# A change to a kernel

A Trainium2 kernel in raw Bass. Each change is traced through the code before it is run; then its result is given, and at the end why.

## The inputs

From the reference program:

~~~python
D_MODEL = 1024
BATCH = 1
SEQ = 128
DEPTH = 2
DEC_BATCH = 1
DEC_SEQ = 512
PAST_LEN = 128
GRID_W = 64
HEAD_DIM = 64
A_HEADS = 8
A_KV_HEADS = 2
B_HEADS = 8
NA_ROWS = 8
NA_COLS = 16
Q_BLOCK = 128
ROPE_THETA = 10000.0
D_INNER = 2 * D_MODEL
SSD_HEAD_DIM = 64
SSD_HEADS = D_INNER // SSD_HEAD_DIM
SSD_GROUPS = 4
SSD_STATE = 128
SSD_CONV = 5
SSD_CHUNK = 128
D_FF = 2816
N_MOD = 9
N_ATTN_LAYERS = (DEPTH + 1) // 2
N_SSD_LAYERS = DEPTH // 2
EPS = 1e-6
A_Q = A_HEADS * HEAD_DIM
A_KV = A_KV_HEADS * HEAD_DIM
B_W = B_HEADS * HEAD_DIM
ATTN_IN = A_Q + 2 * A_KV + 3 * B_W
ATTN_OUT = A_Q + B_W
SSD_BC = SSD_GROUPS * SSD_STATE
SSD_CONV_DIM = D_INNER + 2 * SSD_BC
SSD_IN = D_INNER + SSD_CONV_DIM + 2 * SSD_HEADS
kernel_name = "hybrid_flow_gqa_natten_ssd_macaron"
~~~

The reference program's inputs, by name, type and shape:

~~~text
x_prompt: float32 [1, 128, 1024]
x_sample: float32 [1, 512, 1024]
cache_attn_k: float32 [1, 1, 128, 2, 64]
cache_attn_v: float32 [1, 1, 128, 2, 64]
cache_na_k: float32 [1, 1, 128, 8, 64]
cache_na_v: float32 [1, 1, 128, 8, 64]
state_ssd_fwd: float32 [1, 1, 32, 64, 128]
state_ssd_bwd: float32 [1, 1, 32, 64, 128]
c: float32 [1, 1024]
c_ctx: float32 [1024]
w_mod: float32 [2, 1024, 9216]
b_mod: float32 [2, 9216]
norm_pre: float32 [2, 3, 1024]
norm_post: float32 [2, 3, 1024]
ffn_w_gate: float32 [2, 2, 1024, 2816]
ffn_w_up: float32 [2, 2, 1024, 2816]
ffn_w_down: float32 [2, 2, 2816, 1024]
attn_w_in: float32 [1, 1024, 2304]
attn_w_out: float32 [1, 1024, 1024]
attn_q_norm: float32 [1, 64]
attn_k_norm: float32 [1, 64]
na_rpb: float32 [1, 8, 15, 31]
ssd_w_in: float32 [1, 1024, 5184]
ssd_conv_w: float32 [1, 5, 3072]
ssd_conv_b: float32 [1, 3072]
ssd_dt_bias: float32 [1, 64]
ssd_a_log: float32 [1, 2, 32]
ssd_d: float32 [1, 32]
ssd_norm: float32 [1, 2048]
ssd_w_out: float32 [1, 2048, 1024]
~~~

## The kernel

This version passes the check below. Parts that the changes do not touch are left out, as marked.

~~~python
import concourse.bass as bass
from concourse import mybir
from contextlib import ExitStack
import numpy as np
F32 = mybir.dt.float32
F32R = mybir.dt.float32r
ACT = mybir.ActivationFunctionType
ALU = mybir.AluOpType
AXX = mybir.AxisListType.X
D = 1024
KD = D // 128
CTX, LAT = 128, 512
T = CTX + LAT
# ... lines 14 to 23 left out
BLK = T // 128
ZT, XT, BCT = 16, 16, 8
# ... lines 26 to 39 left out
def phases_of(s):
# ... lines 41 to 48 left out
    return [Phase("sz", s, AHEAD, KD, "F", "sz", freer="act"), Phase("sdt", s, 1, KD, "M", "sdt"),
            Phase("szB", s, ZT - AHEAD, KD, "M", "sz", AHEAD, freer="act"), Phase("sx", s, XT + BCT, KD, "M", "sx"),
            Phase("soutA", s, KD, KD, "M", "soutA"),
            Phase("soutB", s, KD, KD, "L", "soutB")]
def units_of(phases):
    units = []
    for p in phases:
# ... lines 56 to 63 left out
        else:
            order = [*range(XT, p.N), *range(XT)] if p.name == "sx" else range(p.N)
# ... lines 66 to 75 left out
        u.before = [tenant[b] for b in u.banks if b in tenant]
# ... lines 77 to 99 left out
GROUPS, GH = 4, 8
LATE = (4, 3, 2)
PREPASS = [(j, g) for g in range(GROUPS) for j in LATE]
ITEMS = [(j, g) for j in range(BLK) for g in range(GROUPS)]
STATES = [(j, g, 1) for j, g in PREPASS] + [(j, g, w) for j, g in ITEMS for w in ((0, 1) if j == 0 else (0,) if j < BLK - 1 else ())]
# ... lines 105 to 123 left out
        job.before = []
# ... lines 125 to 130 left out
def build(nc, d, subs):
# ... lines 132 to 147 left out
    with ctx:
# ... lines 149 to 190 left out
        vt = at("vt", [128, BLK, 128], 55296)
# ... lines 192 to 206 left out
        xs = at("xs", [128, XT + BCT, T], 0)
# ... lines 208 to 212 left out
        dtt = at("dtt", [128, BLK, 64], 83968)
        da = at("da", [128, BLK, 64], 85248)
        wdt = at("wdt", [128, 2, BLK, 32], 86528)
        cd = at("cd", [128, BLK, 64], 87808)
        dtr = at("dtr", [128, T], 89088)
        cw = at("cw", [128, 24, 6], 91648)
        svec = at("svec", [128, 2 * XT + 64 + 1], 92224)
        dvec, gvec, arow, dtb = svec[:, 0:XT], svec[:, XT:2 * XT], svec[:, 32:96], svec[:, 96:97]
# ... lines 221 to 226 left out
        ec = at("ec", [128, 2, BLK, 32], 89088)
        lndt = at("lndt", [128, BLK, 64], 90368)
        cols_a = mflat[:, 0:1280].rearrange("p (j r) -> p j r", j=BLK)
        cols_d = nbuf[:, T:3 * T].rearrange("p (j r) -> p j r", j=BLK)
# ... lines 231 to 252 left out
        P = ctx.enter_context(nc.psum_tensor("P", [128, 8, 512], F32))
# ... lines 254 to 347 left out
        cb_done = sem("cb_done")
        xw_done = sem("xw_done")
        s_sum = sem("s_sum")
        s_done = sem("s_done")
# ... lines 352 to 354 left out
        m_done = sem("m_done")
# ... lines 356 to 380 left out
        def chunk(j):
            return slice(128 * j, 128 * j + 128)
# ... lines 383 to 393 left out
        def y_bank(i):
            return 7 if ITEMS[i][0] == BLK - 1 and i % 2 else 6
# ... lines 396 to 434 left out
        def _(sp):
# ... lines 436 to 484 left out
            def ssd_states(p):
# ... lines 486 to 491 left out
                for i, (j, g) in enumerate(ITEMS):
                    if i >= 2:
                        sp.wait_ge(y_done, i - 1)
                    sp.dma_start(zin[:, i % 2, :, :], d["zspill"][4 * g:4 * g + 4][:, :, chunk(j)].rearrange("f p t -> p f t")).then_inc(z_back[i % 2], 16)
                    if 1 <= i <= GROUPS:
                        for w in range(2):
                            k = 2 * (i - 1) + w
                            sp.wait_ge(s_done, len(PREPASS) + k + 1)
                            sp.dma_start(d["s_ctx"][w][:, 512 * (i - 1):512 * i], so[:, k % 4, :]).then_inc(st_out[k % 4], 16)
                sp.wait_ge(y_done, len(ITEMS))
# ... lines 502 to 528 left out
        def _(pool):
# ... lines 530 to 537 left out
            def blocks(j, t):
                n = 2 * j + t
                if n == 0:
                    pool.wait_ge(rows_done, 2)
                    pool.wait_ge(unit_done, by_name["soutA", 4].u0)
                    pool.wait_ge(xs_done, XT + BCT + 2)
                if n >= 2:
                    pool.wait_ge(seg_done, 2 * (GROUPS * (j - 1) + 2 * t + 2))
                G.tensor_tensor(rk[t].rearrange("p (h l) -> p h l", h=GH), bc_mid(rk_rows[:, t, chunk(j)], GH), bc_last(hmask, 128),
# ... lines 547 to 551 left out
            def offs(i):
                pool.wait_ge(offm_done, i - GROUPS + 1)
                G.tensor_tensor(toff[:, i % 2, 0:512], toff[:, i % 2, 0:512], toff[:, i % 2, 512:1024], ALU.add).then_inc(off_sum, 1)
            def squares(i):
                j, g = ITEMS[i]
# ... lines 557 to 559 left out
                if g == 0:
                    G.tensor_tensor(ssq[:, chunk(j)], sq4[:, 0:128], sq4[:, 128:256], ALU.add).then_inc(g_add, 1)
                else:
# ... lines 563 to 565 left out
                    G.tensor_tensor(ssq[:, chunk(j)], ssq[:, chunk(j)], sq4[:, 0:128], ALU.add).then_inc(g_add, 1)
            def scan():
                blocks(0, 0)
                blocks(0, 1)
                for i in range(-1, len(ITEMS)):
                    nxt = i + 1
                    if nxt < len(ITEMS):
                        both(nxt, 0)
                        if ITEMS[nxt][0]:
# ... lines 575 to 578 left out
                    if nxt < len(ITEMS):
                        j, g = ITEMS[nxt]
                        if g % 2 and j + 1 < BLK:
                            blocks(j + 1, g // 2)
                squares(len(ITEMS) - 1)
# ... lines 584 to 607 left out
        def _(act):
# ... lines 609 to 735 left out
                load_bias(1)
                for i in range(len(jobs) + 1):
                    if i and jobs[i - 1].kind != "gl":
                        shares(jobs[i - 1])
                    if i < len(jobs):
                        exps(jobs[i])
                        if jobs[i].kind == "nl" and jobs[i].b == 3 and jobs[i].t < 2:
                            load_bias(jobs[i].t + 2)
                    if i:
                        turn(jobs[i - 1])
            def convolved(u):
                q, n = u.u - u.p.u0, u.n
                b = q % 2
                if n == 20:
                    for i in range(4):
                        act.wait_ge(z_out[i], 16 * len(z_units[i::4]))
                act.wait_ge(conv_done, q + 3)
                nc.scalar.activation(xs[:, n, 0:CTX], cv[:, b, 0:CTX], ACT.Silu)
                nc.scalar.activation(xs[:, n, CTX:T], cv[:, b, CTX + 4:T + 4], ACT.Silu).then_inc(xs_done, 1)
            def decays(m):
                A = nc.scalar.activation
                if m == 0:
                    act.wait_ge(sp_dve, 1)
                    A(ex[0:64, :], neg[0:64, :], ACT.Exp).then_inc(sp_act, 1)
                    act.wait_ge(sp_dve, 2)
                    A(sp_ln[0:64, :], up[0:64, :], ACT.Ln).then_inc(sp_act, 1)
                    act.wait_ge(ssd_in, 64)
                    A(arow, arow, ACT.Exp).then_inc(sp_act, 1)
                    nc.scalar.copy(identr, ident)
                    nc.scalar.copy(tmaskr, tmask)
                if m == 2:
                    act.wait_ge(dt_floor, 1)
                    A(lndt[:, :, :], lndt[:, :, :], ACT.Ln).then_inc(ln_done, 1)
                if m == 3:
                    act.wait_ge(dec_sum, 1)
                    A(wdt[:, :, :, :], P[:, 6, 0:320].rearrange("p (w j h) -> p w j h", w=2, j=BLK), ACT.Exp).then_inc(dec_exp, 1)
                    A(cd[:, :, :], P[:, 7, 0:320].rearrange("p (j h) -> p j h", j=BLK), ACT.Exp).then_inc(dec_exp, 1)
                if m == 4:
                    act.wait_ge(dec_sum, 2)
                    A(ec[:, :, :, :], P[:, 6, 0:320].rearrange("p (w j h) -> p w j h", w=2, j=BLK), ACT.Exp).then_inc(dec_exp, 1)
                if m in (5, 6):
                    act.wait_ge(rows_sum, m - 4)
                    if m == 6:
                        act.wait_ge(rows_done, 1)
                    nc.scalar.copy(hi_rows.bitcast(F32R), flat(3)[:, 0:T]).then_inc(rows_hi, 1)
            def scan():
                A = nc.scalar.activation
                act.wait_ge(xs_done, XT + BCT + 2)
                for g in range(GROUPS):
                    act.wait_ge(b_tr, g + 1)
                    if g:
                        act.wait_ge(s_sum, len(LATE) * g)
                    nc.scalar.copy(btok[:, 0:128 * len(LATE)], P[:, 5, 0:128 * len(LATE)]).then_inc(b_cp, 1)
                def tokens_of(j):
                    act.wait_ge(b_tr, GROUPS + j + 1)
                    act.wait_ge(s_sum, sum(1 for x in STATES[len(PREPASS):] if x[0] < j) + len(PREPASS))
                    nc.scalar.copy(btok[:, :], P[:, 7, :]).then_inc(b_cp, 1)
                def exps(i, hf):
                    act.wait_ge(seg_done, 2 * i + hf + 1)
                    if i >= 2:
                        act.wait_ge(diag_done, i - 1)
                    A(em[:, i % 2, 512 * hf:512 * hf + 512], P[:, 0, :], ACT.Exp).then_inc(e_done, 1)
                    if i or hf:
                        act.wait_ge(em_add, 2 * i + hf)
                    A(eb, P[:, 1, :], ACT.Exp).then_inc(e_done, 1)
                def square_y(i):
                    j, g = ITEMS[i]
                    act.wait_ge(y_done, i + 1)
                    if i:
                        act.wait_ge(g_add, i)
                    nc.scalar.square(sq4[:, :].rearrange("p (q l) -> p q l", q=4), xs[:, 4 * g:4 * g + 4, chunk(j)]).then_inc(g_sq, 1)
                for i in range(-1, len(ITEMS)):
                    nxt = i + 1
                    if nxt < len(ITEMS):
                        act.wait_ge(x_tr, len(PREPASS) + nxt + 1)
                        if nxt >= 2:
                            act.wait_ge(diag_done, nxt - 1)
                            act.wait_ge(xw_done, max(n for n, x in enumerate(STATES) if n >= len(PREPASS) and x[0:2] <= ITEMS[nxt - 2]) + 1)
                        nc.scalar.copy(xtok[:, nxt % 2, :], P[:, 2, :]).then_inc(x_cp, 1)
                        exps(nxt, 0)
# ... lines 816 to 824 stand in the diff
                    nc.scalar.copy((xh if f < KD else yh)[:, f % KD, :], xs[:, f, :]).then_inc(y_high, 1)
                for f in range(KD):
                    high_y(f)
                square_y(len(ITEMS) - 1)
                for f in range(KD, ZT):
                    high_y(f)
            for c in range(2):
                for q in range(2):
                    act.wait_ge(cond_spread, 2 * c + q + 1)
                    nc.scalar.activation(sc[c][:, 512 * q:512 * q + 512], P[:, 2 * c + q, :], ACT.Silu).then_inc(silu_c, 1)
                if c == 0:
                    act.wait_ge(cols_in, 16)
                    nc.scalar.activation(cond_cols[:, :, :], cond_cols[:, :, :], ACT.Silu).then_inc(cols_silu, 1)
            for h in range(2):
                act.wait_ge(x_in[h], 16)
                for k in range(KD):
                    square(PRE, 0, h, k)
            root(PRE, 0, 0)
            root(PRE, 0, 1)
            high(units[0])
            for q in range(2):
                act.wait_ge(scale_sum, 1)
                nc.scalar.copy(scale_rows[0:2, 512 * q:512 * q + 512], P[0:2, 4 + q, :]).then_inc(scale_cp, 1)
            high(units[1])
            for k in range(KD):
                shifted(0, 0, k)
                if k == KD - 3:
                    high(units[2])
            for u in units:
                p, s = u.p, u.p.s
                if 2 < u.u + 2 < len(units):
                    high(units[u.u + 2])
                where, i = u.place
                if p.name == "ain" and not where:
                    prepare(i - AHEAD)
                if where == "L0" and i:
                    post_square(s, 0, units[p.u0 + i - 1], i - 1)
                    post_factor(s, i - 1)
                if where == "L1":
                    window0(s, i, (p.name, s))
                if where == "F0" and not s and i in FIRST_NORMED:
                    shifted(0, 1, FIRST_NORMED[i])
                if where == "F0" and s:
                    last = phases_of(s - 1)[-1].name
                    window1(s, i, (last, s - 1))
                if s == 2 and p.name == "guA" and u.u == p.u0 + 2 * AHEAD:
                    act.wait_ge(sc_in, 32)
                    for c in range(2):
                        nc.scalar.activation(sc[c][:, :], sc[c][:, :], ACT.Silu).then_inc(silu_c, 1)
                if p.name in ("guA", "guB") and u.n % 2 == 0:
                    if u.event >= 2:
                        act.wait_ge(hh_done, u.event - 1)
                    act.wait_ge(unit_done, u.u + 1)
                    nc.scalar.activation(tokens(sg[:, u.event % 2, :], u), acc(u), ACT.Silu).then_inc(sg_done, 1)
                elif p.name == "sx":
                    q, n = u.u - p.u0, u.n
                    b = q % 2
                    act.wait_ge(unit_done, u.u + 1)
                    act.wait_ge(conv_done, q + 1)
                    nc.scalar.copy(pad[:, b, 2:2 + CTX], acc(u)[:, 0, 0:CTX])
                    nc.scalar.copy(pad[:, b, CTX + 6:C + 6], acc(u)[:, 0, CTX:C])
                    nc.scalar.copy(pad[:, b, C + 6:T + 6], acc(u)[:, 1, :]).then_inc(pad_done, 1)
                    if q:
                        convolved(units[u.u - 1])
                    if u.u == p.u1 - 1:
                        convolved(u)
                elif p.name in ("sz", "szB"):
                    if p.name == "szB":
                        decays(u.n)
                    i, n = z_units.index(u), p.w0 + u.n
                    if i >= 4:
                        act.wait_ge(z_out[i % 4], 16 * (i // 4))
                    act.wait_ge(ssd_in, 64)
                    act.wait_ge(unit_done, u.u + 1)
                    z = tokens(zb[:, i % 4, :], u)
                    nc.scalar.activation(z, acc(u), ACT.Silu).then_inc(freed["act"], len(u.hs))
                    act.wait_ge(freed["act"], u.freed)
                    nc.scalar.activation(z, z, ACT.Copy, scale=gvec[:, n:n + 1]).then_inc(z_scaled, 1)
                    act.wait_ge(z_scaled, i + 1)
                    c0, c1 = C * u.hs[0], C * u.hs[-1] + C
# ... lines 905 to 914 left out
        def _(dve):
# ... lines 916 to 984 left out
            def mod_tile(t):
# ... lines 986 to 992 left out
                products = first_products[:, :] if t < KD else nbuf[:, 0:D]
                for c in range(2):
                    if t == 0:
                        dve.wait_ge(silu_c, 2 * c + 2)
                    V.scalar_tensor_tensor(products if c == 0 else w, w, 1.0, sc[c][:, :], ALU.mult, ALU.mult,
# ... lines 998 to 1012 left out
            def prepare(i):
# ... lines 1014 to 1017 left out
                if i == 6:
                    dve.wait_ge(va_tr, 1)
                    V.tensor_copy(vt[:, :, :], flat(3)[:, 0:T].rearrange("p (b c) -> p b c", b=BLK)).then_inc(at_free, 1)
# ... lines 1021 to 1073 left out
            def decays(m):
# ... lines 1075 to 1095 left out
                    me(V.tensor_tensor(ng, ng, e, ALU.mult))
                    me.wait()
                    me(V.tensor_tensor(v, ng, mx, ALU.add))
                    me.wait()
                    V.memset(tick[:, 0:1], 0.0).then_inc(sp_dve, 1)
                if m == 2:
                    dve.wait_ge(dt_tr, 1)
                    me(V.tensor_copy(dtt[:, :, :], P[:, 7, 0:320].rearrange("p (j h) -> p j h", j=BLK)))
                    me.wait()
                    V.tensor_scalar(lndt[:, :, :], dtt[:, :, :], 1e-37, None, ALU.max).then_inc(dt_floor, 1)
                    dve.wait_ge(sp_act, 3)
                    V.scalar_tensor_tensor(da[:, :, :], dtt[:, :, :], -1.0, bc_mid(arow, BLK), ALU.mult, ALU.mult).then_inc(da_done, 1)
                    dve.wait_ge(da_done, 1)
                    me(V.memset(cols_d, 0.0))
                    me.wait()
                if m == 3:
                    dve.wait_ge(ln_done, 1)
                    for src, dst in ((da, cols_a), (lndt, cols_d)):
                        rows = dst.rearrange("p j (g w k h) -> p j g w k h", g=GROUPS, w=2, k=4)
                        heads = src[:, :, :].rearrange("p j (w g h) -> p j w g h", w=2, g=GROUPS)
                        for w in range(2):
                            for k in range(4):
                                if src is da or k >= 2:
                                    ins = V.tensor_scalar(rows[:, :, :, w, k, :], heads[:, :, w, :, :],
                                                          -1.0 if src is da and k >= 2 else 1.0, None, ALU.mult)
                    ins.then_inc(cols_done, 1)
                    dve.wait_ge(dec_exp, 2)
                    for w in range(2):
                        ins = V.tensor_tensor(wdt[:, w, :, :], wdt[:, w, :, :], dtt[:, :, 32 * w:32 * w + 32], ALU.mult)
                    ins.then_inc(wdt_done, 1)
                if m in (5, 6):
                    t = m - 5
                    rows, hi = rk_rows[:, t, :], hi_rows
                    dve.wait_ge(rows_hi, t + 1)
                    me(V.tensor_scalar(rows, flat(3)[:, 0:T], kmask[:, 0:1], None, ALU.mult))
                    me.wait()
                    me(V.scalar_tensor_tensor(rows, hi, kmask[:, 1:2], rows, ALU.mult, ALU.add))
                    me.wait()
                    me(V.tensor_scalar(lk[:, t, :], rows, kmask[:, 2:3], kmask[:, 3:4], ALU.mult, ALU.add))
                    me.wait()
                    V.tensor_scalar(rows, rows, kmask[:, 3:4], kmask[:, 2:3], ALU.mult, ALU.add).then_inc(rows_done, 1)
            def scan():
                heads = lambda ap: ap.rearrange("p (h q) -> p h q", h=GH)
                def weighted(n, src):
                    j, g, w = STATES[n]
                    if n >= 2:
                        dve.wait_ge(s_sum, n - 1)
                    V.tensor_tensor(heads(xw[:, n % 2, :]), heads(src), bc_last(wdt[:, w, j, GH * g:GH * g + GH], HD),
                                    ALU.mult).then_inc(xw_done, 1)
                def take(n):
                    j, g, w = STATES[n]
                    cols = slice(512 * g, 512 * g + 512)
                    dve.wait_ge(s_sum, n + 1)
                    if j == 0:
                        k = n - len(PREPASS)
                        if k >= 4:
                            dve.wait_ge(st_out[k % 4], 16)
                        V.tensor_copy(so[:, k % 4, :], P[:, 4 if n % 2 else 7, :]).then_inc(s_done, 1)
                        return
                    decay = bc_last(cd[:, j, 32 * w + GH * g:32 * w + GH * g + GH], HD)
                    if w == 0:
                        src = dst = sf[:, cols]
                        bank = 7
                    else:
                        src, dst = sbw[:, j - 1, cols], sbw[:, j - 2, cols]
                        bank = 4 if n % 2 else 7
                    dve.wait_ge(s_done, n) if n else None
                    me(V.tensor_tensor(heads(dst), heads(src), decay, ALU.mult))
                    me.wait()
                    V.tensor_tensor(dst, dst, P[:, bank, :], ALU.add).then_inc(s_done, 1)
                dve.wait_ge(lo_done, by_name["soutA", 4].u0 + 2)
                dve.wait_ge(wdt_done, 1)
                for q in range(len(PREPASS) + 1):
                    if q < len(PREPASS):
                        dve.wait_ge(x_tr, q + 1)
                        weighted(q, P[:, 6 if q % 2 else 2, :])
                    if q:
                        if q == 1:
                            dve.wait_ge(st_in, 32)
                        take(q - 1)
# ... lines 1176 to 1182 stand in the diff
                    j, g = ITEMS[i]
                    dve.wait_ge(diag_done, i + 1)
                    for q in range(4):
                        y = xs[:, 4 * g + q, chunk(j)]
                        ins = V.scalar_tensor_tensor(y, y, dvec[:, 4 * g + q:4 * g + q + 1], P[:, y_bank(i), 128 * q:128 * q + 128], ALU.mult, ALU.add)
                    ins.then_inc(y_evac, 1)
                    dve.wait_ge(y_evac, i + 1)
                    dve.wait_ge(z_back[i % 2], 16 * (i // 2 + 1))
                    y = xs[:, 4 * g:4 * g + 4, chunk(j)]
                    V.tensor_tensor(y, y, zin[:, i % 2, :, :], ALU.mult).then_inc(y_done, 1)
                def takes(i):
                    for n, x in enumerate(STATES):
                        if n >= len(PREPASS) and x[0:2] == ITEMS[i]:
                            if x[0]:
                                dve.wait_ge(off_done, i - GROUPS + 1)
                            take(n)
                def low_y(f):
                    h, l = (xh, xl) if f < KD else (yh, yl)
                    k = f % KD
                    dve.wait_ge(y_high, f + 1)
                    if f >= KD:
                        dve.wait_ge(y_split, f - KD + 1)
                    V.tensor_tensor(l[:, k, :], xs[:, f, :], h[:, k, :].bitcast(F32), ALU.subtract).then_inc(y_split, 1)
                for i in range(-1, len(ITEMS)):
                    nxt = i + 1
                    if 0 <= i < GROUPS:
                        takes(i)
                    if nxt < len(ITEMS):
                        j, g = ITEMS[nxt]
                        if j:
                            if nxt < GROUPS + 2:
                                for k in range(2):
                                    dve.wait_ge(st_out[2 * (nxt % 2) + k], 32)
                            if nxt >= GROUPS + 2:
                                dve.wait_ge(diag_done, nxt - 1)
                            dve.wait_ge(off_done, nxt - GROUPS + 1)
                            V.tensor_tensor(toff[:, nxt % 2, :].rearrange("p (w h q) -> p w h q", w=2, h=GH),
                                            P[:, 4:6, :].rearrange("p w (h q) -> p w h q", h=GH),
                                            ec[:, :, j, GH * g:GH * g + GH].rearrange("p w (h o) -> p w h o", o=1).to_broadcast([128, 2, GH, HD]),
                                            ALU.mult).then_inc(offm_done, 1)
                        products(nxt, 0)
                        for n, x in enumerate(STATES):
                            if n >= len(PREPASS) and x[0:2] == (j, g):
                                dve.wait_ge(x_cp, nxt + 1)
                                weighted(n, xtok[:, nxt % 2, :])
                        products(nxt, 1)
                    if i >= GROUPS:
                        takes(i)
                    if i == len(ITEMS) - 1:
                        for f in range(KD):
                            low_y(f)
                    if i >= 0:
                        take_y(i)
                for f in range(KD, ZT):
                    low_y(f)
            def gated_floor():
                dve.wait_ge(g_tot, 1)
                V.tensor_scalar(ey[:, :, :], P[:, 6:8, 0:C], EPS / (128 * ZT), EPS * EPS,
                                ALU.mult, ALU.add).then_inc(g_eps, 1)
            for t in range(KD - 1):
                mod_tile(t)
            low(units[0])
            mod_tile(KD - 1)
            low(units[1])
            dve.wait_ge(in_sem, 16 * 4)
            for h in range(2):
                dve.wait_ge(x_in[h], 16)
            def with_bias(lo, n):
                dve.wait_ge(mod_mac, made(lo + n))
                me(V.tensor_tensor(mod[:, lo:lo + n, :], mod[:, lo:lo + n, :], bmod[:, lo:lo + n, :], ALU.add))
                me.wait()
            def pre_factor(s):
                m0 = SHIFT[s]
                if s:
                    with_bias(m0, 2 * KD)
                else:
                    with_bias(0, KD)
                    dve.wait_ge(scale_tr, 1)
                    me(V.tensor_tensor(mod[:, KD:2 * KD, :], P[:, 3, 0:2 * KD].rearrange("p (t c) -> p t c", c=2), bmod[:, KD:2 * KD, :], ALU.add))
                    me.wait()
# ... lines 1263 to 1371 left out
        def _(pe):
# ... lines 1373 to 1401 left out
            def first_units(us):
                for u in us:
                    pe.wait_ge(lo_done, u.u + 1)
                for k in range(KD):
                    pe.wait_ge(xn_ready[0], k + 1)
                    for u in us:
                        ins = products(u, k, xh, xl)
                        if k == KD - 1:
                            ins.then_inc(unit_done, 1)
            def products(u, k, rh, rl):
                for w, m in ((wh, rh), (wh, rl), (wl, rh)):
                    for i, h in enumerate(u.hs):
                        ins = nc.tensor.matmul(P[:, u.banks[i], 0:C], w[:, u.u % SPLITS, k * 128:(k + 1) * 128],
                                               m[:, k, C * h:C * h + C],
                                               start=(k == 0 and w is wh and m is rh),
                                               stop=(k == u.p.nk - 1 and w is wl))
                return ins
            def unit(u):
# ... lines 1420 to 1424 left out
                for k in range(p.nk):
# ... lines 1426 to 1450 left out
                    ins = products(u, k, rh, rl)
# ... lines 1452 to 1533 left out
            def prepare(i, tenth, s):
# ... lines 1535 to 1538 left out
                    if i:
                        pe.wait_ge(at_free, i)
                    else:
                        pe.wait_ge(xn_ready[1], KD * (s + 1))
                    pe.wait_ge(hq_sq, i + 1)
                    for b in range(2):
                        ins = nc.tensor.matmul(P[:, 6 + b, 0:C], hones, sqb[:, i % 2, b * C:(b + 1) * C], start=True, stop=True)
                    ins.then_inc(hq_sum, 1)
                if tenth == 0 and i == 6:
                    pe.wait_ge(at_free, 5)
                    for b in range(BLK):
                        ins = nc.tensor.transpose(flat(3)[:, 128 * b:128 * b + 128], pt[:, 5, 128 * b:128 * b + 128], ident)
                    ins.then_inc(va_tr, 1)
            mm = nc.tensor.matmul
            def decays(place, s):
                if place == (2, 0):
                    pe.wait_ge(sp_dve, 3)
                    pe.wait_ge(xn_ready[1], KD * (s + 1))
                    for j in range(BLK):
                        ins = nc.tensor.transpose(P[:, 7, 64 * j:64 * j + 64], dtr[0:64, chunk(j)], ident[0:64, 0:64])
                    ins.then_inc(dt_tr, 1)
                if place == (3, 0):
                    pe.wait_ge(da_done, 1)
                    for w in range(2):
                        mm(P[:, 6, 160 * w:160 * w + 160].rearrange("p (j h) -> p j h", j=BLK), tri[:, 2 + w, :],
                           da[:, :, 32 * w:32 * w + 32], start=True, stop=True)
                    mm(P[:, 7, 0:320], ones[:, :], da[:, :, :].rearrange("p j h -> p (j h)"), start=True, stop=True).then_inc(dec_sum, 1)
                if place == (4, 0):
                    pe.wait_ge(dec_exp, 2)
                    for w in range(2):
                        ins = mm(P[:, 6, 160 * w:160 * w + 160].rearrange("p (j h) -> p j h", j=BLK), tri[:, w, :],
                                 da[:, :, 32 * w:32 * w + 32], start=True, stop=True)
                    ins.then_inc(dec_sum, 1)
                if place in ((5, 0), (6, 5)):
                    t = place[0] - 5
                    pe.wait_ge(cols_done, 1)
                    if t == 0:
                        pe.wait_ge(dec_exp, 3)
                    else:
                        pe.wait_ge(rows_done, 1)
                    for j in range(BLK):
                        for r in range(4):
                            c = 128 * t + 32 * r
                            rows = flat(3)[32 * r:32 * r + 32, chunk(j)]
                            mm(rows, cols_d[:, j, c:c + 32], ident, start=True, stop=False)
                            ins = mm(rows, cols_a[:, j, c:c + 32], tri[:, r % 2, :], start=False, stop=True)
                    ins.then_inc(rows_sum, 1)
            def scan(last):
                pe.wait_ge(freed["dve"], last.freed)
                pe.wait_ge(rows_done, 2)
                def turn_x(j, g, bank):
                    for q in range(4):
                        ins = nc.tensor.transpose(P[:, bank, 128 * q:128 * q + 128], xs[:, 4 * g + q, chunk(j)], ident)
                    ins.then_inc(x_tr, 1)
                def turn_b(j, bank):
                    for g in range(GROUPS):
                        ins = nc.tensor.transpose(P[:, bank, 128 * g:128 * g + 128], xs[:, XT + g, chunk(j)], ident)
                    ins.then_inc(b_tr, 1)
                def state(n, bank):
                    j, g, w = STATES[n]
                    pe.wait_ge(xw_done, n + 1)
                    c = LATE.index(j) if n < len(PREPASS) else g
                    mm(P[:, bank, :], btok[:, 128 * c:128 * c + 128], xw[:, n % 2, :], start=True, stop=True).then_inc(s_sum, 1)
                def turn_late(g):
                    for c, j in enumerate(LATE):
                        ins = nc.tensor.transpose(P[:, 5, 128 * c:128 * c + 128], xs[:, XT + g, chunk(j)], ident)
                    ins.then_inc(b_tr, 1)
                for q in range(len(PREPASS) + 1):
                    if q < len(PREPASS):
                        j, g = PREPASS[q]
                        pe.wait_ge(xs_done, BCT + 4 * g + 4 + 2)
                        if q >= 2:
                            pe.wait_ge(xw_done, q - 1)
                        turn_x(j, g, 6 if q % 2 else 2)
                        if q == 0:
                            turn_late(0)
                    if q:
                        pe.wait_ge(b_cp, (q - 1) // len(LATE) + 1)
                        if q >= 3:
                            pe.wait_ge(s_done, q - 2)
# ... lines 1619 to 1630 stand in the diff
                    pe.wait_ge(rk_done, 2 * j + t + 1)
                    if i or hf:
                        pe.wait_ge(e_done, 2 * (2 * i + hf))
                    for w in range(2):
                        r = 64 * (g % 2) + 32 * w
                        mm(P[:, w, :], lk[r:r + 32, t, chunk(j)], rk[t][r:r + 32, 512 * hf:512 * hf + 512], start=True, stop=False)
                    for w in range(2):
                        ins = mm(P[:, w, :].rearrange("p (h l) -> p h l", h=4), identr, bc_mid(tmaskr[:, w, :], 4),
                                 start=False, stop=True)
                    ins.then_inc(seg_done, 1)
                def states_of(i):
                    j, g = ITEMS[i]
                    for n, x in enumerate(STATES):
                        if n >= len(PREPASS) and x[0:2] == (j, g):
                            pe.wait_ge(b_cp, GROUPS + j + 1)
                            pe.wait_ge(s_done, n - 1 if j == 0 else n)
                            state(n, 4 if j == 0 and n % 2 else 7)
                for i in range(-1, len(ITEMS)):
                    nxt = i + 1
                    if 0 <= i < GROUPS:
                        states_of(i)
                    if nxt < len(ITEMS):
                        j, g = ITEMS[nxt]
                        if nxt == 0:
                            pe.wait_ge(xw_done, len(PREPASS))
# ... lines 1656 to 1663 stand in the diff
                                pe.wait_ge(s_done, len(PREPASS) + 2 * GROUPS)
                            else:
                                pe.wait_ge(offm_done, nxt - GROUPS)
                            pe.wait_ge(st_in, 32)
                            if j >= 2:
                                pe.wait_ge(s_done, nxt + GROUPS + len(PREPASS) - 3)
                            for w in range(2):
# ... lines 1671 to 1676 stand in the diff
                        if j:
                            states_of(i)
                        pe.wait_ge(m_done, 2 * i + 2)
                        pe.wait_ge(x_cp, i + 1)
                        if i:
                            pe.wait_ge(y_evac, i - 1 if y_bank(i) != y_bank(i - 1) and i >= 2 else i)
                        if j:
                            pe.wait_ge(off_sum, i - GROUPS + 1)
                        for q in range(4):
                            pair = [(P[64 * v:64 * v + 64, y_bank(i), 128 * q:128 * q + 128], 2 * q + v) for v in range(2)]
                            for out, h in pair:
                                ins = mm(out, xtok[:, i % 2, 64 * h:64 * h + 64], em[:, i % 2, 128 * h:128 * h + 128], start=True, stop=(j == 0))
                            if j:
# ... lines 1690 to 1699 stand in the diff
                    ins = mm(P[:, 6 + h, 0:C], ones[:, :], ssq[:, C * h:C * h + C], start=True, stop=True)
                ins.then_inc(g_tot, 1)
            def scale(k):
                pe.wait_ge(scale_in[k], 16)
                for b in range(2):
                    ins = mm(P[0:2, 4 + b, :], cond_cols[:, k, :], wscale[:, k, 512 * b:512 * b + 512], start=(k == 0), stop=(k == KD - 1))
                if k == KD - 1:
                    ins.then_inc(scale_sum, 1)
            pe.wait_ge(rows_in, 16)
            for q in range(4):
                mm(P[:, q, :], ones[0:1, :], cond_rows[0:1, 512 * q:512 * q + 512], start=True, stop=True).then_inc(cond_spread, 1)
            pe.wait_ge(cols_silu, 1)
            scale(0)
            for h in range(2):
                for k in range(KD):
                    total(PRE, 0, h, k)
                scale(h + 1)
            for k in range(3, KD):
                scale(k)
            pe.wait_ge(scale_cp, 2)
            pe.wait_ge(in_sem, 16 * 4)
            pe.wait_ge(silu_c, 4)
            for t in range(KD):
                ins = mm(P[:, 3, 2 * t:2 * t + 2], scale_rows[0:2, 128 * t:128 * t + 128], ident[0:2, 0:2], start=True, stop=True)
            ins.then_inc(scale_tr, 1)
            first_units(units[0:2])
            for u in units:
                if u.u >= 2:
                    unit(u)
                if u.p.name == "ain" and u.u == u.p.u1 - 1:
                    attention(u.p)
                if u.p.name == "sx" and u.u == u.p.u1 - 1:
                    scan(u)
            total(POST, last_sub, 1, KD - 1)
def constants():
    i = np.arange(128)
    rot = np.zeros((128, 128), np.float32)
    for o in range(0, 128, 32):
        for q in range(16):
            rot[o + 16 + q, o + q] = -1.0
            rot[o + q, o + 16 + q] = 1.0
    return np.concatenate([np.eye(128), (i[:, None] // 64 == i[None] // 64), rot], 1).astype(np.float32)
def rotary_tables():
    t = np.arange(LAT, dtype=np.int32)
    inv = (1.0 / (np.float32(10000.0) ** (np.arange(16, dtype=np.float32) / np.float32(16)))).astype(np.float32)
    f = np.arange(128)
    pos = np.where((f[:, None] % 64) < 32, t[None] // 64, t[None] % 64).astype(np.float32)
    ang = (pos * inv[f % 16][:, None]).astype(np.float32)
    return np.stack([np.cos(ang), np.sin(ang)], 1).astype(np.float32)
def neighbourhood_tables(rpb):
    r, c = np.arange(8), np.arange(16)
    out = np.full((HEADS, 16, 8, 3, 32, 8), NEG, np.float32)
    for w, (q0, k0) in enumerate(((0, 0), (16, 8), (48, 32))):
        first = np.clip(q0 + c - 8, 0, 48)
        for i in range(16):
            for j in range(32):
                if first[i] <= k0 + j < first[i] + 16:
                    dc = k0 + j - q0 - i + 15
                    out[:, i, :, w, j, :] = rpb[:, r[None, :] - r[:, None] + 7, dc]
    return out.reshape(4, 2, 128, 3, 256).transpose(0, 2, 1, 3, 4).reshape(4, 128, 6 * 256)
def kernel(**inp):
    import concourse.bacc as bacc
    from concourse.bass_utils import run_bass_kernel_spmd as run
    subs = SUBS
    nc = bacc.Bacc("TRN2", target_bir_lowering=False, num_devices=1, dynamic_dma_scratch_size=1024)
    arrays, d = {}, {}
    def put(name, a):
        a = np.ascontiguousarray(a)
        arrays[name + "_d"] = a
        d[name] = nc.dram_tensor(name + "_d", a.shape, F32, kind="ExternalInput").ap()
    I = {k: np.asarray(v) for k, v in inp.items()}
    def feat(a):
        return a.T.reshape(-1, 128, a.shape[0]).transpose(1, 0, 2)
    def units(w):
        K, N = w.shape
        return w.reshape(K // 128, 128, N // 128, 128).transpose(2, 1, 0, 3).reshape(N // 128, 128, K)
    put("x", feat(np.concatenate([I["x_prompt"][0], I["x_sample"][0]])))
    put("cond_cols", feat(np.stack([I["c_ctx"], I["c"][0]])))
    put("cond_rows", np.stack([I["c_ctx"], I["c"][0]]).reshape(1, 2 * D))
    put("wscale", I["w_mod"][0][:, D:2 * D].reshape(KD, 128, D))
# ... lines 1780 to 1802 left out
    cdim = 128 * (XT + BCT)
# ... lines 1804 to 1809 left out
    put("cw", conv.reshape(6, XT + BCT, 128).transpose(2, 1, 0))
    per_tile = lambda a: a.reshape(XT, 128).T
# ... lines 1812 to 1834 left out
~~~

## The check

Each version is built for the chip and then run in the instruction-level simulator with its race detector on. The run must end, and the outputs must be finite and agree with the reference within bounds. A version can fail by a data race, a semaphore race, a deadlock, NaN or inf, wrong values, a read of memory that it has not written, or a refusal by the build. The simulator fills memory that was never written with NaN and refuses most reads of bytes that still belong to an earlier tile.

## Change 1, to the kernel above

~~~diff
--- before.py
+++ after.py
@@ -816,9 +816,11 @@
                     if i >= 1:
                         square_y(i - 1)
                     if nxt < len(ITEMS):
+                        if i > 0 and ITEMS[i][1] == 0 and ITEMS[i][0] < BLK - 1:
+                            tokens_of(ITEMS[i][0])
                         exps(nxt, 1)
-                        if ITEMS[nxt][1] == 0 and ITEMS[nxt][0] < BLK - 1:
-                            tokens_of(ITEMS[nxt][0])
+                        if nxt == 0:
+                            tokens_of(0)
                 def high_y(f):
                     act.wait_ge(y_done, GROUPS * (BLK - 1) + f // 4 + 1)
                     act.wait_ge(off_done, len(ITEMS) - GROUPS)
@@ -1176,7 +1178,7 @@
                 def products(i, hf):
                     j, g = ITEMS[i]
                     dve.wait_ge(em_add, 2 * i + hf + 1)
-                    dve.wait_ge(cb_done, j + 1)
+                    dve.wait_ge(cb_done, i + 1)
                     m = em[:, i % 2, 512 * hf:512 * hf + 512].rearrange("p (h l) -> p h l", h=4)
                     V.tensor_tensor(m, m, bc_mid(P[:, 3, 128 * g:128 * g + 128], 4), ALU.mult).then_inc(m_done, 1)
                 def take_y(i):
@@ -1619,12 +1621,11 @@
                         state(q - 1, 7 if q % 2 else 4)
                         if q % len(LATE) == 0 and q < len(PREPASS):
                             turn_late(PREPASS[q][1])
-                def products(j):
+                def products(i):
+                    j, g = ITEMS[i]
                     if j:
-                        pe.wait_ge(m_done, 2 * GROUPS * j)
-                    for g in range(GROUPS):
-                        ins = mm(P[:, 3, 128 * g:128 * g + 128], xs[:, XT + g, chunk(j)], xs[:, XT + 4 + g, chunk(j)], start=True, stop=True)
-                    ins.then_inc(cb_done, 1)
+                        pe.wait_ge(m_done, 2 * (i - GROUPS + 1))
+                    mm(P[:, 3, 128 * g:128 * g + 128], xs[:, XT + g, chunk(j)], xs[:, XT + 4 + g, chunk(j)], start=True, stop=True).then_inc(cb_done, 1)
                 def segments(i, hf):
                     j, g = ITEMS[i]
                     t = g // 2
@@ -1656,8 +1657,7 @@
                         else:
                             pe.wait_ge(x_cp, nxt)
                         turn_x(j, g, 2)
-                        if g == 0:
-                            products(j)
+                        products(nxt)
                         segments(nxt, 0)
                         if j:
                             if nxt == GROUPS:
@@ -1671,6 +1671,10 @@
                                 ins = mm(P[:, 4 + w, :], xs[:, XT + 4 + g, chunk(j)], (sf if w == 0 else sbw[:, j - 1, :])[:, 512 * g:512 * g + 512],
                                          start=True, stop=True)
                             ins.then_inc(off_done, 1)
+                        if i > 0 and ITEMS[i][1] == 0 and ITEMS[i][0] < BLK - 1:
+                            j = ITEMS[i][0]
+                            pe.wait_ge(s_done, len(PREPASS) + sum(1 for x in STATES[len(PREPASS):] if x[0] < j))
+                            turn_b(j, 7)
                         segments(nxt, 1)
                     if i >= 0:
                         j, g = ITEMS[i]
@@ -1690,10 +1694,9 @@
                                 for out, h in pair:
                                     ins = mm(out, toff[:, i % 2, 64 * h:64 * h + 64], ident, start=False, stop=True)
                         ins.then_inc(diag_done, 1)
-                    if nxt < len(ITEMS) and ITEMS[nxt][1] == 0 and ITEMS[nxt][0] < BLK - 1:
-                        j = ITEMS[nxt][0]
-                        pe.wait_ge(s_done, len(PREPASS) + sum(1 for x in STATES[len(PREPASS):] if x[0] < j))
-                        turn_b(j, 7)
+                    if nxt == 0:
+                        pe.wait_ge(s_done, len(PREPASS))
+                        turn_b(0, 7)
             def gated_totals():
                 pe.wait_ge(g_add, len(ITEMS))
                 for h in range(2):
~~~

### Trace

1. The diff, hunk by hunk:
   - ACT `scan`: `tokens_of(j)` for j = 1..3 moves to the next item's trip, before `exps(nxt, 1)`. `tokens_of(0)` stays on the first trip. Touched: PSUM bank 7, `btok`, `b_tr`, `s_sum`, `b_cp`.
   - DVE `products`: the wait becomes `dve.wait_ge(cb_done, i + 1)`. It guards a read of bank 3.
   - PE `products`: takes an item and writes one 128-column piece of bank 3. It waits `m_done >= 2 * (i - GROUPS + 1)` when j > 0, and `cb_done` rises once per item.
   - PE loop: `products(nxt)` runs on every trip that has a next item.
   - PE loop: `turn_b(j, 7)` for j = 1..3 is placed before `segments(nxt, 1)`.
   - PE tail: the old `turn_b` remains only for `nxt == 0`.

2. Counts. BLK = 5 and GROUPS = 4 give 20 items. PREPASS has 12 entries. STATES has 12 + 8 (j = 0) + 4 each for j = 1, 2, 3, which is 32.

3. Trips of the moved `turn_b`. The condition `i > 0 and ITEMS[i][1] == 0 and ITEMS[i][0] < BLK - 1` holds at i = 4, 8, 12. Item 0 is served by `nxt == 0`, and j = 4 is excluded. `b_tr` is 4 after the late turns, then 5, 6, 7, 8. `tokens_of(j)` waits for `GROUPS + j + 1`, which is 5, 6, 7, 8. The ACT condition is the same, so the counts match.

4. Does the moved turn deadlock? At i = 4, PE waits `s_done >= 12 + 8 = 20`. DVE reaches 20 in `takes(3)`, at the start of its trip i = 3, from states 18 and 19 that PE issues in its own trip 3. ACT at i = 4 runs `exps(5, 0)`, `square_y(3)`, then `tokens_of(1)`.
   `square_y(3)` needs `y_done` 4, from `take_y(3)` in DVE trip 3. That trip needs segments (4, 1), which PE issued in its trip 3. `tokens_of(1)` needs `b_tr` 6 and `s_sum` 20. PE's `turn_b` precedes `segments(5, 1)`, which waits `e_done >= 22`, given by `exps(5, 0)`. Nothing points backward.

5. Middle and last turns. At i = 8 the wait is `s_done >= 24`, from `takes(7)` in DVE trip 7, after states 20 to 23. At i = 12 it is 28, from `takes(11)`. Each preceding PE trip has issued the states, so both are reachable.

6. Does PE use `btok` before the copy? In trip 4, `states_of(4)` comes after the turn and waits `b_cp >= GROUPS + j + 1 = 6`. State 20 writes bank 7 only after ACT's copy has read it. The copy overwrites `btok` after `s_sum >= 20`, so the j = 0 readers are done. For j = 2 the copy needs 24. Bank 7 and `btok` stay ordered.

7. Does the assignment `j = ITEMS[i][0]` leak? `segments` unpacks its own j, and `if i >= 0` reassigns `j, g = ITEMS[i]`. No reader sees the clobbered name.

8. Counts of `cb_done`. PE increments once per item, so item i sits at i + 1, which is what DVE waits for. Columns 128g to 128g+127 of item i are therefore written before they are read. Item 4 overwrites item 0's columns after `m_done >= 2 * (4 - 3) = 2`, both halves of item 0. Item 19 waits for 32, covering items 0 to 15. Byte for byte, write-after-read is closed.

9. Is bank 3 closed as a bank? All four pieces, `P[:, 3, 128 * g:...]`, are 512 bytes each in one 2 KiB bank on all 128 partitions. The Trainium skill's PSUM page says that two engines on the same bank and quadrant at once raise a collision even at disjoint columns, and that the guard must go by bank. The old code had one `m_done >= 8 * j` wait before four matmuls and one `cb_done` after the last, so no read could meet a write.

10. The first trips with the new code. PE trip i = 0: `states_of(0)` waits `xw_done` 13 and 14. DVE's order for item 0 is `products(0, 0)`, `weighted(12)`, `weighted(13)`, `products(0, 1)`. PE then waits `x_cp >= 1`, turns x into bank 2, and runs `products(1)` with no `m_done` wait because j = 0. It writes columns 128..255 of bank 3.
    DVE's `products(0, 1)` reads columns 0..127 of that bank. Its release needs only `em_add` 2 and `cb_done` 1. PE has waited for nothing that follows this read: `xw_done` 14 was signalled before it. The two accesses are unordered.

11. A middle trip, i = 8. The last PE wait on `m_done` before `products(9)` is in the tail of trip 7, `2 * 7 + 2 = 16`, covering items 0 to 7. `products(9)` itself asks for `2 * 6 = 12`. The other waits before it are `x_cp >= 9` and those inside earlier calls; ACT copies xtok for item 8 before it runs `exps(8, 0)`.
    So both reads of item 8, columns 0..127, may run while PE writes columns 128..255. `states_of(8)` now lies after the write, so even `products(8, 0)` is not forced to be first.

12. The last trip with a write, i = 18: `products(19)` asks for 32, and the tail of trip 17 gave 36, items 0 to 17. Item 18's reads are unguarded against it. The gap exists at every item.

13. Could another wait in the trip order it by chance? `segments(nxt, 0)` waits `e_done`, but comes after `products(nxt)` and concerns ACT, not DVE. `pe.wait_ge(m_done, 2 * i + 2)` in the diag part comes after as well. No line closes it.

14. Operand legality: the single matmul has the same shapes, K = 128 and 128 columns, start and stop both set. Its `first_mm` clears bits in the bank, but no group is open there, so no value is lost.

15. Weighing. The token move is sound by steps 3 to 6, and the values would be right byte by byte. The remaining fault is PE writing bank 3 while DVE reads another piece of it, possible from item 1 on. Every other bank handover printed here is kept by whole banks. The forecast is a bank conflict reported as a race. The doubt is whether the detector looks at banks or only at bytes; by bytes alone this version would pass.

Verdict before the run: it fails with a data race (chance of passing: 37 in 100).

### Result

The version failed with a data race.

~~~text
PsumBankConflict: PSUM bank conflict (core 0): DVE READ(P) and the earlier PE WRITE(P) both use PSUM bank 3, partitions 0-31, and nothing orders them: the earlier instruction is PE instruction #13774 and engine DVE is only synchronized with PE instructions through #13763.
Prior Instruction I-26935 :  PE Matmult out=[dt.float32@P_set+1664:[[4096, 128], [1, 128]]] in=[dt.float32@xs_75_set+13440:[[15360, 128], [1, 128]], dt.float32@xs_75_set+10880:[[15360, 128], [1, 128]]] start_tensor_calc=True stop_tensor_calc=True tile_size=(128, 128) tile_position=(0, 0)  update:S[cb_done]++1
Current Instruction I-10227 : DVE TensorTensor wait:S[cb_done]>=1 out=[dt.float32@mraw_set+512:[[2048, 128], [1, 512]]] in=[dt.float32@mraw_set+512:[[2048, 128], [1, 512]], dt.float32@P_set+1536:[[4096, 128], [0, 4], [1, 128]]] op=AluOpType.mult  update:S[m_done]++1
~~~

## Trying a fix

Step 10 found it: `P_set+1664` is bank 3, column 128, PE's `products(1)`; DVE's `P_set+1536` with `mraw_set+512` and `S[cb_done]>=1` is `products(0, 1)`. PE must wait for both reads of every earlier item, so the guard belongs in its `products`.

~~~diff
--- before.py
+++ after.py
@@ -1624,6 +1624,6 @@
                 def products(i):
                     j, g = ITEMS[i]
-                    if j:
-                        pe.wait_ge(m_done, 2 * (i - GROUPS + 1))
+                    if i:
+                        pe.wait_ge(m_done, 2 * i)
                     mm(P[:, 3, 128 * g:128 * g + 128], xs[:, XT + g, chunk(j)], xs[:, XT + 4 + g, chunk(j)], start=True, stop=True).then_inc(cb_done, 1)
                 def segments(i, hf):
~~~

PE now writes item i's piece only after all 2 * i earlier reads, and DVE reads after `cb_done` i + 1, so bank 3 alternates. The risk is a deadlock from the earlier wait, but item i - 1's products need only segments, transposes and off products of PE's preceding trips. The tail already asks for that count. The per-item products and moved tokens remain. Pool's left-out waits and a hidden second fault are the doubt. Chance of passing: 89 in 100.

The patched version passed the check.

The pass bears out the `products` wait; the patched version was not run on a chip. The patch cures the fault and keeps the moved turns and per-item writes. It gives up writing one piece while DVE reads the previous item's, and `segments(nxt, 0)` queues behind that wait.

The try's "need only segments, transposes and off products" is false: on the way to these reads DVE also waits for `s_sum` and `diag_done`, which PE raises in preceding trips, and for counts that ACT, Pool and SP raise (`x_cp`, `em_add`, `z_back`).

## Why change 1 failed

The deciding rule is bank ownership, applied by the message and stated by the Trainium skill's PSUM page: disjoint columns of one bank and quadrant still conflict. Before the change, one wait for all reads of the previous block stood before the four matmuls, and one count followed them. After it, the wait in `products` itself went only up to the reads of the columns it overwrites, and for j = 0 there was none; no other wait before the write covered both reads of the item just before.

The fault can show on a chip too: the page reports error 1004 and wrong data in colliding reads when the accesses overlap (not run here).

The trace in hindsight. The forecast was right. Step 10 decided it by naming the exact pair of accesses, and step 9 gave the rule.

Step 12 is loose in "The gap exists at every item": it exists for items 0 to 18, because no `products(20)` follows item 19.

Step 15's "Every other bank handover printed here is kept by whole banks" was asserted, not traced. Its doubt whether the detector looks at banks or only at bytes is settled: banks. The token move that steps 3 to 6 found sound stands in the patched version, which passed.

To carry over. When one producer pass over a PSUM bank is split into per-slice writes with per-slice semaphore counts, check that each write is ordered against the other engine's reads of every slice in the same bank and quadrant, not only against those of the slice it overwrites.
